# A change to a kernel

A Trainium2 kernel in Tile for eight cores. Each change is traced through the code before it is run; then its result is given, and at the end why.

## The inputs

From the reference program:

~~~python
D_MODEL = 1024
BATCH = 1
SEQ = 2048
DEPTH = 2
DEC_BATCH = 1
DEC_SEQ = 512
PAST_LEN = 128
HEAD_DIM = 64
N_HEADS = D_MODEL // HEAD_DIM
N_KV_HEADS = N_HEADS // 4
GROUP = N_HEADS // N_KV_HEADS
ATTN_WIDTH = N_HEADS * HEAD_DIM
KV_WIDTH = N_KV_HEADS * HEAD_DIM
ATTN_IN_WIDTH = 2 * ATTN_WIDTH + 2 * KV_WIDTH
WINDOW = 128
BLOCK = 128
NUM_BUCKETS = 32
MAX_DISTANCE = 128
N_FGROUPS = 4
FGROUP_CH = D_MODEL // N_FGROUPS
FOURIER_WIDTH = D_MODEL
RMS_EPS = 1e-6
N_MIXERS = 2
N_ATTN_LAYERS = (DEPTH + 1) // 2
N_FOURIER_LAYERS = DEPTH // 2
kernel_name = "hybrid_window_gqa_fnet_encoder"
_drawn_inputs = setup_float32
def setup_float32(seed: int = 0) -> dict:
    key = jax.random.key(0)
    ks = jax.random.split(key, 12)
    f32 = jnp.float32
    return {
        "x_prompt": jax.random.normal(ks[0], (BATCH, SEQ, D_MODEL), f32),
        "x_sample": jax.random.normal(ks[1], (DEC_BATCH, DEC_SEQ, D_MODEL), f32),
        "rel_bias": 0.5 * jax.random.normal(ks[2], (NUM_BUCKETS, N_HEADS), f32),
        "attn_norm": 1.0 + 0.02 * jax.random.normal(ks[3], (N_ATTN_LAYERS, D_MODEL), f32),
        "attn_w_in": jax.random.normal(ks[4], (N_ATTN_LAYERS, D_MODEL, ATTN_IN_WIDTH), f32) * D_MODEL ** -0.5,
        "attn_w_out": jax.random.normal(ks[5], (N_ATTN_LAYERS, ATTN_WIDTH, D_MODEL), f32) * ATTN_WIDTH ** -0.5,
        "attn_sink": 0.5 * jax.random.normal(ks[6], (N_ATTN_LAYERS, N_HEADS), f32),
        "fourier_norm": 1.0 + 0.02 * jax.random.normal(ks[7], (N_FOURIER_LAYERS, D_MODEL), f32),
        "fourier_w_gate": jax.random.normal(ks[8], (N_FOURIER_LAYERS, D_MODEL, FOURIER_WIDTH), f32) * D_MODEL ** -0.5,
        "fourier_w_out": jax.random.normal(ks[9], (N_FOURIER_LAYERS, FOURIER_WIDTH, D_MODEL), f32) * FOURIER_WIDTH ** -0.5,
        "final_norm": 1.0 + 0.02 * jax.random.normal(ks[10], (D_MODEL,), f32),
    }
def setup_float32(seed=0):
    import zlib
    import numpy as np
    out = dict(_drawn_inputs(seed))
    spreads = {}
    factors = {'attn_norm': 8.0, 'attn_sink': 8.0, 'fourier_norm': 36.032, 'final_norm': 8.532}
    for name, (base, spread) in spreads.items():
        noise = np.random.default_rng([zlib.crc32(name.encode()), seed]).standard_normal(out[name].shape)
        drawn = base * np.exp(spread * noise) if base else spread * noise
        out[name] = __import__('jax').numpy.asarray(drawn.astype(out[name].dtype))
    for name, factor in factors.items():
        out[name] = (out[name] * factor).astype(out[name].dtype)
    return out
def setup_inputs():
    return {k: jnp.asarray(v).astype(jnp.bfloat16) for k, v in setup_float32(0).items()}
~~~

## The kernel

This version passes the check below.

~~~python
import functools
import math
from contextlib import ExitStack
import ml_dtypes
import numpy as np
from concourse import bass, mybir
from concourse.kernels.custom_comms.operand import DstId, remote_transfer
from concourse.libnrt import (
    TRN2_NUM_CORES_PER_NODE,
    PhysicalAddress,
    get_dma_mask_from_physical,
    logical_to_physical_core_id,
)
AF = mybir.ActivationFunctionType
ALU = mybir.AluOpType
BF = mybir.dt.bfloat16
F16 = mybir.dt.float16
F32 = mybir.dt.float32
GROUP = [list(range(8))]
BIG = 1e30
def input_shard_spec():
    rows = (None, ("core_a", "core_b", "hbm"), None)
    return {"x_prompt": rows, "x_sample": rows}
@functools.cache
def _physical(node_parity):
    return tuple(logical_to_physical_core_id(lg, node_parity, trn_type="TRN2") for lg in range(TRN2_NUM_CORES_PER_NODE))
@functools.cache
def _route(node_parity, phys, to_rank_of):
    table = _physical(node_parity)
    logical = table.index(phys)
    rank = logical % 8
    dst = table[logical - rank + to_rank_of % 8]
    pa = PhysicalAddress.from_phys(dst)
    return DstId(rid=pa.rid, pnc=pa.pnc), get_dma_mask_from_physical(phys, dst)
def _rank(node_parity, phys):
    return _physical(node_parity).index(phys) % 8
def _some(mask, n, turn):
    bits = [e for e in range(16) if mask >> e & 1]
    bits = bits[-n:] if turn % 2 else bits[:n]
    return sum(1 << e for e in bits)
def _bucket(rel):
    half = 16
    n = -rel
    ret = (n < 0).astype(np.int32) * half
    n = np.abs(n)
    max_exact = half // 2
    large = max_exact + (
        np.log(np.maximum(n, 1) / max_exact) / math.log(128 / max_exact) * (half - max_exact)
    ).astype(np.int32)
    large = np.minimum(large, half - 1)
    return ret + np.where(n < max_exact, n, large)
def _constants():
    c = {}
    rel = np.arange(512) - 127 - 128
    hot = np.zeros((33, 512))
    inside = np.abs(rel) <= 128
    bucket = _bucket(rel)
    hot[bucket[inside], np.nonzero(inside)[0]] = -1.0
    hot[32, ~inside] = BIG
    c["hot"] = hot.astype(ml_dtypes.bfloat16)
    tab = np.zeros((8, 322))
    tab[0, 320] = BIG
    tab[7, 321] = BIG
    for r in range(8):
        pos = 64 * (r - 2) + np.arange(320)
        tab[r, :320][(pos < 0) | (pos >= 512)] = BIG
    c["tab"] = tab.astype(ml_dtypes.bfloat16)
    c["idn"] = np.eye(128).astype(np.float16)
    eye = np.eye(128)
    c["flip"] = np.stack([eye[::-1], np.kron(np.eye(2), np.eye(64)[::-1])], 1).astype(ml_dtypes.bfloat16)
    ch = np.arange(256)[:, None]
    w = []
    for lo in (0, 64):
        k = np.arange(lo, lo + 65)[None, :]
        w += [np.cos(2 * np.pi * ch * k / 256) * 2, np.sin(2 * np.pi * ch * k / 256) * 2]
    w = np.concatenate(w, 1).reshape(2, 128, 260).transpose(1, 0, 2)
    c["cdft"] = np.ascontiguousarray(w).astype(np.float16)
    def seq(S, parts, nrt):
        r = np.arange(S // 4)[:, None]
        m = np.arange(S // 4)[None, :]
        out = []
        for n1 in range(4):
            th = 2 * np.pi * ((r * (4 * m + n1)) % S) / S
            out += [np.cos(th), -np.sin(th)]
        a = np.stack(out) / math.sqrt(S)
        a = a.reshape(4, 2, nrt, parts, S // 4).transpose(3, 0, 1, 2, 4)
        return np.ascontiguousarray(a).astype(np.float16)
    c["sdp"] = seq(2048, 128, 4)
    c["sds"] = seq(512, 64, 2)
    return c
def kernel(tc, ins, outs):
    nc = tc.nc
    C = {k: nc.inline_tensor(v, name="c_" + k) for k, v in _constants().items()}
    win = ins["attn_w_in"][0].rearrange("(kt p) n -> p kt n", p=128)
    TT = [(0, 128), (1, 128), (2, 64)]
    with ExitStack() as ctx:
        enter = ctx.enter_context
        sb = enter(tc.tile_pool(name="sb", bufs=1))
        wk = enter(tc.tile_pool(name="wk", bufs=5))
        ps = enter(tc.tile_pool(name="ps", bufs=1, space=bass.MemoryType.PSUM))
        c1 = ExitStack()
        l1 = c1.enter_context(tc.tile_pool(name="l1", bufs=1))
        pid = nc.gpsimd.partition_id()
        NB = {"s": 4, "t": 2, "p": 2}
        rr = [0]
        def psum(shape, dt=F32, tag=None):
            if tag is None:
                tag = "spst"[rr[0] % 4]
                rr[0] += 1
            return ps.tile(shape, dt, name="ps_" + tag, tag=tag, bufs=NB[tag])
        def w16(shape, name, dt=BF):
            return wk.tile(shape, dt, name=name, tag="w16")
        def evac(out, in_, eng):
            if eng == "v":
                nc.vector.tensor_copy(out, in_)
            else:
                nc.scalar.copy(out, in_)
        warm = l1.tile([128, 512], BF, name="warm")
        nc.vector.memset(warm[:], 0.0)
        eps = sb.tile([128, 1], F32, name="eps")
        nc.vector.memset(eps[:], 1024e-6)
        one = sb.tile([128, 2], F32, name="one")
        nc.vector.memset(one[:], 1.0)
        def table(func):
            nc.scalar.activation(one[:, 1:2], one[:, 0:1], func)
        table(AF.Sqrt)
        ones = sb.tile([128, 128], BF, name="ones")
        nc.vector.memset(ones[:], 1.0)
        wp = psum([128, 512], tag="p")
        for _ in range(14):
            nc.tensor.matmul(wp[:], lhsT=warm[:, 0:128], rhs=warm[:], start=True, stop=True)
        xt = l1.tile([128, 3, 1024], BF, name="xt")
        xp = ins["x_prompt"][0].rearrange("(t p) d -> p t d", p=128)
        idf = sb.tile([128, 128], F16, name="idf")
        gin = l1.tile([16, 128], BF, name="gin")
        wkv = l1.tile([128, 8, 512], BF, name="wkv")
        nc.sync.dma_start(out=xt[:, 0], in_=xp[:, 0])
        nc.scalar.dma_start(out=idf[:], in_=C["idn"][:])
        nc.scalar.dma_start(out=gin[0:8], in_=ins["attn_norm"][0].rearrange("(k p) -> k p", p=128))
        nc.scalar.dma_start(out=gin[8:16], in_=ins["fourier_norm"][0].rearrange("(k p) -> k p", p=128))
        nc.sync.dma_start(out=xt[:, 1], in_=xp[:, 1])
        nc.sync.dma_start(out=xt[0:64, 2], in_=ins["x_sample"][0])
        nc.sync.dma_start(out=wkv[:, 0:4], in_=win[:, 0:4, 1024:1536])
        nc.sync.dma_start(out=wkv[:, 4:8], in_=win[:, 4:8, 1024:1536])
        wrb = l1.tile([33, 16], BF, name="wrb")
        nc.scalar.dma_start(out=wrb[0:32], in_=ins["rel_bias"][:, :])
        hot = l1.tile([33, 512], BF, name="hot")
        nc.scalar.dma_start(out=hot[:], in_=C["hot"][:])
        msk = l1.tile([128, 322], BF, name="msk")
        nc.gpsimd.dma_start(out=msk[:], in_=C["tab"][bass.ds(pid, 1), :].partition_broadcast(128))
        wg = w16([128, 8, 1024], "wg")
        for c in range(2):
            nc.sync.dma_start(out=wg[:, :, c * 512:c * 512 + 512], in_=win[:, :, 1536 + c * 512:2048 + c * 512])
        wq = w16([128, 8, 1024], "wq")
        for c in range(2):
            nc.sync.dma_start(out=wq[:, :, c * 512:c * 512 + 512], in_=win[:, :, c * 512:c * 512 + 512])
        sink = l1.tile([128, 16], BF, name="sink")
        nc.scalar.dma_start(out=sink[:], in_=ins["attn_sink"][0:1, :].partition_broadcast(128))
        sinks = l1.tile([128, 8], BF, name="sinks")
        sk = ins["attn_sink"][0:1, :].rearrange("o (k x h) -> o k x h", k=2, x=2)
        for x in range(2):
            for k in range(2):
                nc.scalar.dma_start(out=sinks[x * 64:(x + 1) * 64, k * 4:k * 4 + 4],
                                    in_=sk[0:1, k, x, :].partition_broadcast(64))
        flip = l1.tile([128, 2, 128], BF, name="flip")
        nc.scalar.dma_start(out=flip[:], in_=C["flip"][:])
        cdft = sb.tile([128, 2, 260], F16, name="cdft")
        nc.scalar.dma_start(out=cdft[:], in_=C["cdft"][:])
        gfb = sb.tile([128, 1024], BF, name="gfb")
        nc.scalar.dma_start(out=gfb[:], in_=ins["final_norm"].rearrange("(o d) -> o d", o=1).partition_broadcast(128))
        idb = sb.tile([128, 128], BF, name="idb")
        nc.vector.tensor_copy(idb[:], idf[:])
        gT = sb.tile([128, 16], F32, name="gT")
        gT32 = sb.tile([128, 8], F32, name="gT32")
        hT = l1.tile([128, 8, 320], F16, name="hT", tag="hT")
        ss = sb.tile([128, 3], F32, name="ss")
        inv = sb.tile([128, 3], F32, name="inv")
        for t, n in TT:
            sqj = l1.tile([128, 1024], BF, name="sqj", bufs=1)
            h0 = l1.tile([128, 1024], F16, name="h0", bufs=2)
            if t == 1:
                nc.vector.tensor_tensor_reduce(out=sqj[0:n], in0=xt[0:n, t], in1=xt[0:n, t], scale=1.0, scalar=0.0,
                                               op0=ALU.mult, op1=ALU.add, accum_out=ss[0:n, t:t + 1])
            else:
                nc.scalar.activation(sqj[0:n], xt[0:n, t], AF.Square, accum_out=ss[0:n, t:t + 1])
            nc.scalar.activation(inv[0:n, t:t + 1], ss[0:n, t:t + 1], AF.Sqrt, bias=eps[0:n])
            nc.vector.reciprocal(inv[0:n, t:t + 1], inv[0:n, t:t + 1])
            nc.vector.tensor_scalar(h0[0:n], xt[0:n, t], inv[0:n, t:t + 1], None, op0=ALU.mult)
            if t == 0:
                gp = psum([128, 16], BF, tag="t")
                nc.tensor.transpose(gp[:], gin[:], idb[0:16, 0:16])
                nc.vector.tensor_copy(gT[:], gp[:])
                nc.vector.tensor_scalar(gT32[:], gT[:, 0:8], 32.0, None, op0=ALU.mult)
            tp = psum([128, 8, 128], F16)
            for kt in range(8):
                nc.tensor.transpose(tp[:, kt, 0:n], h0[0:n, kt * 128:kt * 128 + 128], idf[0:n, 0:n])
            nc.vector.tensor_tensor(hT[:, :, t * 128:t * 128 + n], tp[:, :, 0:n],
                                    gT32[:].unsqueeze(2).to_broadcast([128, 8, n]), op=ALU.mult)
        kl = l1.tile([128, 2, 320], F16, name="kl")
        for kp in range(2):
            p = psum([128, 320])
            for kt in range(8):
                nc.tensor.matmul(p[:], lhsT=wkv[:, kt, kp * 128:kp * 128 + 128], rhs=hT[:, kt, :],
                                 start=kt == 0, stop=kt == 7)
            evac(kl[:, kp], p[:], "s")
        Vw = l1.tile([128, 4, 256], BF, name="Vw")
        Vs = l1.tile([128, 3, 256], BF, name="Vs")
        vl = l1.tile([128, 768], BF, name="vl")
        for t, n in TT:
            p = psum([128, 256])
            for kt in range(8):
                if t < 2:
                    nc.tensor.matmul(p[:], lhsT=hT[:, kt, t * 128:t * 128 + n], rhs=wkv[:, kt, 256:512],
                                     start=kt == 0, stop=kt == 7)
                else:
                    for e in range(2):
                        nc.tensor.matmul(p[e * 64:e * 64 + 64], lhsT=hT[:, kt, 256:320], rhs=wkv[:, kt, 256:512],
                                         start=kt == 0, stop=kt == 7)
            evac(vl[:, t * 256:t * 256 + 256], p[:], "v")
        GK = w16([128, 8, 2, 320], "GK", F16)
        GV = w16([128, 8, 768], "GV")
        with tc.collective(replica_groups=GROUP, shared_outs=[GK[:], GV[:]], sems=2) as cc:
            a = cc.remote_dma_broadcast_einops(GK[:].rearrange("p r k n -> p r (k n)"), kl[:].rearrange("p k n -> p (k n)"),
                                               remote_sem=cc.sems[0], repeat="R p f -> S p R f")
            b = cc.remote_dma_broadcast_einops(GV[:], vl[:], remote_sem=cc.sems[1], repeat="R p f -> S p R f")
            cc.wait_inc(cc.sems[0], a, acquire=[GK[:]])
            cc.wait_inc(cc.sems[1], b, acquire=[GV[:]])
        kTw = l1.tile([128, 2, 512], F16, name="kTw")
        kTs = l1.tile([128, 2, 5, 64], F16, name="kTs")
        def nb(d):
            return bass.ds((pid + d) % 8, 1)
        nc.vector.tensor_copy(kTw[:, :, 128:384], kl[:, :, 0:256])
        nc.vector.tensor_copy(kTs[:, :, 2], kl[:, :, 256:320])
        nc.vector.tensor_copy(Vw[:, 1:3].rearrange("p b n -> p (b n)"), vl[:, 0:512])
        nc.vector.tensor_copy(Vs[0:64, 1], vl[0:64, 512:768])
        nc.gpsimd.tensor_copy(kTw[:, :, 0:128], GK[:, nb(7), :, 128:256].rearrange("p o k n -> p (o k) n"))
        nc.gpsimd.tensor_copy(kTw[:, :, 384:512], GK[:, nb(1), :, 0:128].rearrange("p o k n -> p (o k) n"))
        nc.gpsimd.tensor_copy(Vw[:, 0], GV[:, nb(7), 256:512].rearrange("p o n -> p (o n)"))
        nc.gpsimd.tensor_copy(Vw[:, 3], GV[:, nb(1), 0:256].rearrange("p o n -> p (o n)"))
        for ch, d in ((0, 6), (1, 7), (3, 1), (4, 2)):
            nc.gpsimd.tensor_copy(kTs[:, :, ch], GK[:, nb(d), :, 256:320].rearrange("p o k n -> p (o k) n"))
            rows = slice((ch % 2) * 64, (ch % 2) * 64 + 64)
            nc.gpsimd.tensor_copy(Vs[rows, ch // 2], GV[rows, nb(d), 512:768].rearrange("p o n -> p (o n)"))
        nsk = l1.tile([128, 16], F32, name="nsk")
        nc.vector.tensor_scalar(nsk[:], sink[:], -1.0, None, op0=ALU.mult)
        nsks = l1.tile([128, 8], F32, name="nsks")
        nc.vector.tensor_scalar(nsks[:], sinks[:], -1.0, None, op0=ALU.mult)
        nc.vector.memset(wrb[32:33], 1.0)
        lp = psum([16, 512])
        nc.tensor.matmul(lp[:], lhsT=wrb[:], rhs=hot[:], start=True, stop=True)
        line = l1.tile([16, 512], BF, name="line")
        nc.vector.tensor_copy(line[:], lp[:])
        lined = nc.dram_tensor("lined", [16, 512], BF)
        nc.scalar.dma_start(out=lined[:], in_=line[:])
        tabp = l1.tile([128, 16, 5, 128], BF, name="tabp")
        def toep(h0, hn, j0, jn, qn):
            base = lined[h0:h0 + hn, :]
            return bass.AP(tensor=base.tensor, offset=base.offset + 128 - qn + j0, ap=[[1, qn], [512, hn], [1, jn]])
        nc.sync.dma_start(out=tabp[:, :, 1:4].rearrange("p h c j -> p h (c j)"), in_=toep(0, 16, 0, 384, 128))
        tabs = l1.tile([128, 8, 320], BF, name="tabs")
        for x in range(2):
            for k in range(2):
                nc.sync.dma_start(out=tabs[x * 64:x * 64 + 64, k * 4:k * 4 + 4], in_=toep(k * 8 + x * 4, 4, 0, 320, 64))
        edge = l1.tile([128, 2], F32, name="edge")
        nc.vector.tensor_copy(edge[:], msk[:, 320:322])
        wo = w16([128, 8, 1024], "wo")
        nc.sync.dma_start(out=wo[:], in_=ins["attn_w_out"][0].rearrange("(kt p) n -> p kt n", p=128))
        def finish_tables():
            nc.vector.tensor_copy(tabp[:, :, 0], tabp[:, :, 1])
            nc.vector.tensor_scalar(tabp[:, :, 1], tabp[:, :, 1], edge[:, 0:1], None, op0=ALU.add)
            nc.vector.tensor_scalar(tabp[:, :, 4], tabp[:, :, 3], edge[:, 1:2], None, op0=ALU.add)
            nc.vector.tensor_tensor(tabs[:], tabs[:], msk[:, 0:320].unsqueeze(1).to_broadcast([128, 8, 320]), op=ALU.add)
        table(AF.Silu)
        sg = l1.tile([128, 8, 320], BF, name="sg")
        for i in range(8):
            p = psum([128, 320])
            for kt in range(8):
                nc.tensor.matmul(p[:], lhsT=wg[:, kt, i * 128:i * 128 + 128], rhs=hT[:, kt, :],
                                 start=kt == 0, stop=kt == 7)
            nc.scalar.activation(sg[:, i], p[:], AF.Silu)
        table(AF.Exp)
        finish_tables()
        qT = l1.tile([128, 8, 256], F16, name="qT")
        qz = l1.tile([128, 8, 128], F16, name="qz")
        nc.gpsimd.memset(qz[:], 0.0)
        def project_q(i):
            kp, h = i // 4, i % 4
            p = psum([128, 320], tag="p")
            for kt in range(8):
                for x in range(2):
                    hd = kp * 8 + x * 4 + h
                    nc.tensor.matmul(p[x * 64:x * 64 + 64], lhsT=wq[:, kt, hd * 64:hd * 64 + 64], rhs=hT[:, kt, :],
                                     start=kt == 0, stop=kt == 7)
            nc.scalar.activation(qT[:, i, :].rearrange("p (b q) -> p b q", b=2),
                                 p[:, 0:256].rearrange("p (b q) -> p b q", b=2)[:, :, ::-1], AF.Copy, scale=-0.125)
            for x in range(2):
                nc.vector.tensor_scalar(qz[x * 64:x * 64 + 64, i, x * 64:x * 64 + 64],
                                        p[x * 64:x * 64 + 64, 256:320][:, ::-1], -0.125, None, op0=ALU.mult)
        og_box = []
        class Group:
            pass
        def scores(g):
            g.pr = [psum([128, 384], tag="s") for _ in range(4)]
            for k in range(4):
                if g.b < 2:
                    i, x = g.kp * 4 + 2 * g.hh + k // 2, k % 2
                    rows = slice(x * 64, x * 64 + 64)
                    nc.tensor.matmul(g.pr[k][:], lhsT=qT[rows, i, g.b * 128:g.b * 128 + 128],
                                     rhs=kTw[rows, g.kp, g.b * 128:g.b * 128 + 384], start=True, stop=True)
                else:
                    nc.tensor.matmul(g.pr[k][:, 0:320], lhsT=qz[:, g.kp * 4 + k],
                                     rhs=kTs[:, g.kp].rearrange("p c k -> p (c k)"), start=True, stop=True)
        def softmax(g):
            n = 384 if g.b < 2 else 320
            s = l1.tile([128, 4, 388], F32, name="s", bufs=2)
            g.P = l1.tile([128, 4, 388], BF, name="P", bufs=2)
            neg = l1.tile([128, 4], F32, name="neg", bufs=3)
            g.sm = l1.tile([128, 4], F32, name="sm", bufs=3)
            if g.b < 2:
                sc = nsk[:].rearrange("p (k x h) -> p k h x", k=2, x=2)[:, g.kp, 2 * g.hh:2 * g.hh + 2]
                nc.gpsimd.tensor_copy(s[:, :, n:n + 1].rearrange("p (h x) o -> p h (x o)", x=2), sc)
            else:
                nc.gpsimd.tensor_copy(s[:, :, n:n + 1], nsks[:, g.kp * 4:g.kp * 4 + 4].unsqueeze(2))
            for k in range(4):
                if g.b < 2:
                    hd = g.kp * 8 + (k % 2) * 4 + 2 * g.hh + k // 2
                    nc.vector.tensor_tensor_reduce(
                        out=s[:, k, 0:384].rearrange("p (c k) -> p c k", k=128),
                        in0=g.pr[k][:].rearrange("p (c k) -> p c k", k=128),
                        in1=tabp[:, hd, 1:4] if g.b == 0 else tabp[:, hd, 0::2], scale=1.0,
                        scalar=nsk[:, hd:hd + 1], op0=ALU.add, op1=ALU.min, accum_out=neg[:, k:k + 1])
                else:
                    i = g.kp * 4 + k
                    nc.vector.tensor_tensor_reduce(out=s[:, k, 0:320], in0=g.pr[k][:, 0:320], in1=tabs[:, i], scale=1.0,
                                                   scalar=nsks[:, i:i + 1], op0=ALU.add, op1=ALU.min,
                                                   accum_out=neg[:, k:k + 1])
                nc.scalar.activation(g.P[:, k, 0:n + 1], s[:, k, 0:n + 1], AF.Exp, bias=neg[:, k:k + 1], scale=-1.0,
                                     accum_out=g.sm[:, k:k + 1])
        def norm(g):
            g.D = l1.tile([128, 4, 128], BF, name="D", bufs=2)
            nc.vector.reciprocal(g.sm[:], g.sm[:])
            fl = flip[:, 0 if g.b < 2 else 1]
            nc.gpsimd.tensor_tensor(g.D[:], fl.unsqueeze(1).to_broadcast([128, 4, 128]),
                                    g.sm[:].unsqueeze(2).to_broadcast([128, 4, 128]), op=ALU.mult)
        def transposes(g):
            g.PT = l1.tile([128, 3, 4, 128], BF, name="PT", bufs=2)
            for kb in range(3):
                m = 64 if g.b == 2 and kb == 2 else 128
                tp = psum([128, 4, 128], tag="t")
                for k in range(4):
                    nc.tensor.matmul(tp[0:m, k], lhsT=g.P[:, k, kb * 128:kb * 128 + m], rhs=g.D[:, k],
                                     start=True, stop=True)
                evac(g.PT[0:m, kb], tp[0:m], "v" if kb == 1 else "s")
        def values(g):
            n = 128 if g.b < 2 else 64
            g.o = psum([128, 2, 128], tag="p")
            for x in range(2):
                kv = 2 * g.kp + x
                for kb in range(3):
                    for e in range(2):
                        out = g.o[e * 64:e * 64 + 64, x]
                        if g.b < 2:
                            nc.tensor.matmul(out, lhsT=Vw[:, g.b + kb, kv * 64:kv * 64 + 64], rhs=g.PT[:, kb, 2 * e + x],
                                             start=kb == 0, stop=kb == 2)
                        else:
                            m = 64 if kb == 2 else 128
                            nc.tensor.matmul(out, lhsT=Vs[0:m, kb, kv * 64:kv * 64 + 64],
                                             rhs=g.PT[0:m, kb, e::2, x * 64:x * 64 + 64],
                                             start=kb == 0, stop=kb == 2)
        def gated(g):
            og = og_box[0]
            if g.b < 2:
                cols = slice(g.b * 128, g.b * 128 + 128)
                v = lambda t: t[:, g.kp * 4 + g.hh:g.kp * 4 + g.hh + 3:2, cols]
                nc.vector.tensor_tensor(v(og), g.o[:], v(sg), op=ALU.mult)
            else:
                v = lambda t: t[:, g.kp * 4:g.kp * 4 + 4, 256:320]
                nc.vector.tensor_tensor(v(og), g.o[:].rearrange("p x (h q) -> p (x h) q", h=2), v(sg), op=ALU.mult)
        groups = []
        for kp in range(2):
            for b, hh in ((0, 0), (0, 1), (1, 0), (1, 1), (2, 0)):
                g = Group()
                g.b, g.kp, g.hh = b, kp, hh
                groups.append(g)
        fill = {0: [2, 3], 1: [4], 2: [5], 3: [6], 4: [7]}
        project_q(0)
        project_q(1)
        og = l1.tile([128, 8, 320], BF, name="og")
        og_box.append(og)
        scores(groups[0])
        softmax(groups[0])
        for k in range(len(groups) + 1):
            if k >= 1:
                transposes(groups[k - 1])
            for i in fill.get(k, ()):
                project_q(i)
            if k + 1 < len(groups):
                scores(groups[k + 1])
            if k >= 1:
                values(groups[k - 1])
            if k < len(groups):
                norm(groups[k])
            if k >= 1:
                gated(groups[k - 1])
            if k + 1 < len(groups):
                softmax(groups[k + 1])
        wg2 = w16([128, 8, 4, 4, 64], "wg2")
        g2s = ins["fourier_w_gate"][0].rearrange("(kt p) (g x c) -> p kt g x c", p=128, g=4, x=4)
        for kt in range(8):
            nc.sync.dma_start(out=wg2[:, kt, :, 0], in_=g2s[:, kt, :, 0])
            nc.sync.dma_start(out=wg2[:, kt, :, 1], in_=g2s[:, kt, :, 3])
            nc.sync.dma_start(out=wg2[:, kt, :, 2:4], in_=g2s[:, kt, :, 1:3])
        sdpt = [w16([128, 2, 2, 4, 512], "sdp%d" % i, F16) for i in range(2)]
        for i in range(2):
            nc.sync.dma_start(out=sdpt[i][:], in_=C["sdp"][:, i::2])
        wo2 = w16([128, 8, 1024], "wo2")
        o2s = ins["fourier_w_out"][0].rearrange("(g x c) n -> c g x n", g=4, x=4)
        o2d = wo2[:].rearrange("p (g e) n -> p g e n", e=2)
        nc.sync.dma_start(out=o2d[0:64, :, 0], in_=o2s[:, :, 0])
        nc.sync.dma_start(out=o2d[64:128, :, 0], in_=o2s[:, :, 3])
        nc.sync.dma_start(out=o2d[0:64, :, 1], in_=o2s[:, :, 1])
        nc.sync.dma_start(out=o2d[64:128, :, 1], in_=o2s[:, :, 2])
        x1 = sb.tile([128, 8, 320], BF, name="x1")
        xg = sb.tile([128, 8, 320], BF, name="xg")
        table(AF.Sqrt)
        sst = psum([128, 4], tag="t")
        def sums(mo, sq):
            for t, n in (TT[0], TT[2], TT[1]):
                nc.tensor.matmul(sst[0:n, t:t + 1], lhsT=sq[:, t * 128:t * 128 + n], rhs=ones[:, 0:1],
                                 start=mo == 0 and t == 0, stop=mo == 7 and t == 1)
        prev = None
        for mo in range(8):
            p = psum([128, 320], tag="sp"[mo % 2])
            for kt in range(8):
                nc.tensor.matmul(p[:], lhsT=wo[:, kt, mo * 128:mo * 128 + 128], rhs=og[:, kt, :], start=kt == 0, stop=False)
            for t, n in TT:
                nc.tensor.matmul(p[:, t * 128:t * 128 + n], lhsT=xt[0:n, t, mo * 128:mo * 128 + 128], rhs=idb[0:n, 0:n],
                                 start=False, stop=t == 2)
            sq = l1.tile([128, 320], BF, name="sq", bufs=2)
            nc.scalar.activation(sq[:], p[:], AF.Square)
            nc.scalar.activation(xg[:, mo], p[:], AF.Copy, scale=gT[:, 8 + mo:9 + mo])
            nc.vector.tensor_copy(x1[:, mo], p[:])
            if prev is not None:
                sums(*prev)
            prev = (mo, sq)
        sums(*prev)
        invt = sb.tile([128, 4], F32, name="invt")
        nc.vector.memset(invt[:], 1.0)
        nc.scalar.activation(invt[:, 0:2], sst[:, 0:2], AF.Sqrt, bias=eps[:])
        nc.scalar.activation(invt[0:64, 2:3], sst[0:64, 2:3], AF.Sqrt, bias=eps[0:64])
        nc.vector.reciprocal(invt[:], invt[:])
        table(AF.Silu)
        invd = sb.tile([128, 3, 128], BF, name="invd")
        for t, n in TT:
            nc.vector.tensor_scalar(invd[0:n, t, 0:n], idb[0:n, 0:n], invt[0:n, t:t + 1], None, op0=ALU.mult)
        invB = sb.tile([128, 320], BF, name="invB")
        c1.close()
        l2 = enter(tc.tile_pool(name="l2", bufs=1))
        s1p = l2.tile([128, 8, 2, 130], BF, name="s1p")
        s1s = l2.tile([64, 8, 130], BF, name="s1s")
        for t, n in (TT[2], TT[0], TT[1]):
            for g in range(4):
                p = psum([128, 260])
                for k in range(2):
                    nc.tensor.matmul(p[0:n], lhsT=xg[:, 2 * g + k, t * 128:t * 128 + n], rhs=cdft[:, k],
                                     start=k == 0, stop=k == 1)
                pv = p[0:n].rearrange("p (e f) -> p e f", e=2)
                dst = s1p[:, 2 * g:2 * g + 2, t] if t < 2 else s1s[:, 2 * g:2 * g + 2]
                if g % 2:
                    nc.vector.tensor_scalar(dst, pv, invt[0:n, t:t + 1], None, op0=ALU.mult)
                else:
                    nc.scalar.activation(dst, pv, AF.Copy, scale=invt[0:n, t:t + 1])
        h2 = l2.tile([128, 8, 320], BF, name="h2")
        p = psum([128, 320], tag="t")
        for t, n in TT:
            nc.tensor.matmul(p[:, t * 128:t * 128 + n], lhsT=ones[0:n], rhs=invd[0:n, t, 0:n], start=True, stop=True)
        nc.scalar.copy(invB[:], p[:])
        for kt in range(8):
            nc.vector.tensor_tensor(h2[:, kt], xg[:, kt], invB[:], op=ALU.mult)
        sds = l2.tile([64, 4, 2, 2, 128], F16, name="sds")
        nc.scalar.dma_start(out=sds[:], in_=C["sds"][:])
        d1p = l2.tile([128, 8, 2, 130], BF, name="d1p")
        d1s = l2.tile([64, 8, 130], BF, name="d1s")
        with tc.collective(replica_groups=GROUP, shared_outs=[d1p[:], d1s[:]], sems=2) as cc:
            b = cc.remote_dma_broadcast_einops(d1s[:], s1s[:], remote_sem=cc.sems[1], rearrange="R p S f -> S p R f")
            a = cc.remote_dma_broadcast_einops(d1p[:].rearrange("p r t f -> p r (t f)"),
                                               s1p[:].rearrange("p r t f -> p r (t f)"),
                                               remote_sem=cc.sems[0], rearrange="R p S f -> S p R f")
            cc.wait_inc(cc.sems[1], b, acquire=[d1s[:]])
            cc.wait_inc(cc.sems[0], a, acquire=[d1p[:]])
        sg2 = l2.tile([128, 8, 320], BF, name="sg2")
        for R in range(8):
            p = psum([128, 320])
            g, e = R // 2, R % 2
            for kt in range(8):
                nc.tensor.matmul(p[:], lhsT=wg2[:, kt, g, 2 * e:2 * e + 2].rearrange("p x c -> p (x c)"), rhs=h2[:, kt, :],
                                 start=kt == 0, stop=kt == 7)
            nc.scalar.activation(sg2[:, R], p[:], AF.Silu, scale=32.0)
        table(AF.Sqrt)
        def butterflies(d, n, rt, name):
            y = l2.tile([n, 4, rt, 130], BF, name="y" + name)
            nc.vector.tensor_tensor(y[:, 0], d[0], d[2], op=ALU.add)
            nc.vector.tensor_tensor(y[:, 2], d[1], d[3], op=ALU.add)
            nc.vector.tensor_tensor(y[:, 1], d[0], d[2], op=ALU.subtract)
            nc.vector.tensor_tensor(y[:, 3], d[1], d[3], op=ALU.subtract)
            T = l2.tile([n, 4, 2, rt, 128], BF, name="T" + name)
            def a(i, r):
                return y[:, i, :, 64:0:-1] if r else y[:, i, :, 0:64]
            def b(i, r):
                return y[:, i, :, 129:65:-1] if r else y[:, i, :, 65:129]
            def neg(o, u, v):
                nc.vector.scalar_tensor_tensor(o, u, -1.0, v, op0=ALU.mult, op1=ALU.subtract)
            def tt(o, u, v, op):
                nc.vector.tensor_tensor(o, u, v, op=op)
            lo, hi = slice(0, 64), slice(64, 128)
            add, sub = ALU.add, ALU.subtract
            tt(T[:, 0, 0, :, lo], a(0, 0), a(2, 0), add)
            tt(T[:, 0, 0, :, hi], a(0, 1), a(2, 1), add)
            tt(T[:, 0, 1, :, lo], b(0, 0), b(2, 0), add)
            neg(T[:, 0, 1, :, hi], b(0, 1), b(2, 1))
            tt(T[:, 2, 0, :, lo], a(0, 0), a(2, 0), sub)
            tt(T[:, 2, 0, :, hi], a(0, 1), a(2, 1), sub)
            tt(T[:, 2, 1, :, lo], b(0, 0), b(2, 0), sub)
            tt(T[:, 2, 1, :, hi], b(2, 1), b(0, 1), sub)
            tt(T[:, 1, 0, :, lo], a(1, 0), b(3, 0), sub)
            tt(T[:, 1, 0, :, hi], a(1, 1), b(3, 1), add)
            tt(T[:, 1, 1, :, lo], a(3, 0), b(1, 0), add)
            tt(T[:, 1, 1, :, hi], a(3, 1), b(1, 1), sub)
            tt(T[:, 3, 0, :, lo], a(1, 0), b(3, 0), add)
            tt(T[:, 3, 0, :, hi], a(1, 1), b(3, 1), sub)
            tt(T[:, 3, 1, :, lo], b(1, 0), a(3, 0), sub)
            neg(T[:, 3, 1, :, hi], b(1, 1), a(3, 1))
            return T
        def seqdft(T, rt, const_of, M, dst):
            dv = dst[:].rearrange("p j (m f) -> p j m f", f=4)
            for n1 in (0, 2, 1, 3):
                p = psum([128, M])
                for ab in range(2):
                    for r in range(rt):
                        nc.tensor.matmul(p[:], lhsT=T[:, n1, ab, r], rhs=const_of(n1, ab, r),
                                         start=ab == 0 and r == 0, stop=ab == 1 and r == rt - 1)
                evac(dv[:, :, :, n1], p[:].rearrange("p (j m) -> p j m", j=8), "s" if n1 % 2 else "v")
        s2p = l2.tile([128, 8, 256], BF, name="s2p")
        s2s = l2.tile([128, 8, 64], BF, name="s2s")
        d2p = l2.tile([128, 8, 256], BF, name="d2p")
        d2s = l2.tile([128, 8, 64], BF, name="d2s")
        u = l2.tile([128, 8, 320], BF, name="u")
        dqs = d1s[:].rearrange("p (q e) f -> p q e f", q=4)
        Ts = butterflies([dqs[:, q] for q in range(4)], 64, 2, "s")
        seqdft(Ts, 2, lambda n1, ab, r: sds[:, n1, ab, r], 128, s2s)
        with tc.collective(replica_groups=GROUP, shared_outs=[d2s[:]], sems=1) as cc:
            b = cc.remote_dma_broadcast_einops(d2s[:], s2s[:], remote_sem=cc.sems[0], rearrange="R p S f -> S p R f")
            cc.wait_inc(cc.sems[0], b, acquire=[d2s[:]])
        dq = d1p[:].rearrange("p (q r) t f -> p q (r t) f", q=4)
        Tp = butterflies([dq[:, q] for q in range(4)], 128, 4, "p")
        seqdft(Tp, 4, lambda n1, ab, r: sdpt[n1 % 2][:, n1 // 2, ab, r], 512, s2p)
        with tc.collective(replica_groups=GROUP, shared_outs=[d2p[:]], sems=1) as cc:
            a = cc.remote_dma_broadcast_einops(d2p[:], s2p[:], remote_sem=cc.sems[0], rearrange="R p S f -> S p R f")
            cc.wait_inc(cc.sems[0], a, acquire=[d2p[:]])
        fo = l2.tile([128, 3, 1024], BF, name="fo")
        ss2 = l2.tile([128, 3, 2], F32, name="ss2")
        inv2 = l2.tile([128, 3], F32, name="inv2")
        gf32 = l2.tile([128, 1024], BF, name="gf32")
        nc.vector.tensor_scalar(gf32[:], gfb[:], 32.0, None, op0=ALU.mult)
        def final(t, n):
            cols = slice(t * 128, t * 128 + n)
            nc.vector.tensor_tensor(u[:, :, cols], d2s[:] if t == 2 else d2p[:, :, cols], sg2[:, :, cols], op=ALU.mult)
            pp = []
            for hf in range(2):
                p = psum([128, 512])
                for R in range(8):
                    nc.tensor.matmul(p[0:n], lhsT=u[:, R, cols], rhs=wo2[:, R, hf * 512:hf * 512 + 512],
                                     start=R == 0, stop=False)
                for k in range(4):
                    nc.tensor.matmul(p[0:n, k * 128:k * 128 + 128], lhsT=x1[:, hf * 4 + k, cols], rhs=idb[:],
                                     start=False, stop=k == 3)
                sqj = l2.tile([128, 512], BF, name="sqj2", bufs=2)
                nc.scalar.activation(sqj[0:n], p[0:n], AF.Square, accum_out=ss2[0:n, t, hf:hf + 1])
                pp.append(p)
            nc.gpsimd.tensor_tensor(inv2[0:n, t:t + 1], ss2[0:n, t, 0:1], ss2[0:n, t, 1:2], op=ALU.add)
            nc.scalar.activation(inv2[0:n, t:t + 1], inv2[0:n, t:t + 1], AF.Sqrt, bias=eps[0:n])
            nc.vector.reciprocal(inv2[0:n, t:t + 1], inv2[0:n, t:t + 1])
            for hf in range(2):
                nc.vector.scalar_tensor_tensor(fo[0:n, t, hf * 512:hf * 512 + 512], pp[hf][0:n], inv2[0:n, t:t + 1],
                                               gf32[0:n, hf * 512:hf * 512 + 512], op0=ALU.mult, op1=ALU.mult)
        spid = nc.sync.partition_id()
        G = {t: w16([n, 8, 1024], "G%d" % t) for t, n in TT}
        def gather(cc, sem, t, n):
            for arm in tc.SwitchCoreId([mybir.EngineType.Pool], n=512):
                par, phys = arm.node_id_4 & 1, arm.pa.phys
                me = _rank(par, phys)
                to, mask = _route(par, phys, 0)
                cc.remote_dma_fused([
                    remote_transfer(dst_ids=[to], dma_engine_mask=_some(mask, 8, me), remote_sem=sem.sem,
                                    src=fo[0:n, t], dst=G[t][:, me])
                ])
                if me == 0:
                    cc.wait_inc(sem, 64, acquire=[G[t][:]])
            with tc.If(spid == 0):
                if t < 2:
                    nc.sync.dma_start(out=outs[0][0].rearrange("(r t p) d -> t p r d", r=8, t=2)[t], in_=G[t][:])
                else:
                    nc.sync.dma_start(out=outs[1][0].rearrange("(r p) d -> p r d", r=8), in_=G[t][:])
        with tc.collective(replica_groups=GROUP, shared_outs=[G[t][:] for t in range(3)], sems=3) as cc:
            for t, n in (TT[2], TT[0], TT[1]):
                final(t, n)
                gather(cc, cc.sems[t], t, n)
~~~

## The check

Each version is built for the chip and then run in the instruction-level simulator with its race detector on. The run must end, and the outputs must be finite and agree with the reference within bounds. A version can fail by a data race, a semaphore race, a deadlock, NaN or inf, wrong values, a read of memory that it has not written, or a refusal by the build. The simulator fills memory that was never written with NaN and refuses most reads of bytes that still belong to an earlier tile. Tile gives a tile its slot at its first write; tiles of one tag take their slots in the order in which the code first writes them, while other ready work may be reordered; a deadlock over slots is found when the kernel is built.

## Change 1, to the kernel above

~~~diff
--- before.py
+++ after.py
@@ -67,7 +67,7 @@
     c["tab"] = tab.astype(ml_dtypes.bfloat16)
     c["idn"] = np.eye(128).astype(np.float16)
     eye = np.eye(128)
-    c["flip"] = np.stack([eye[::-1], np.kron(np.eye(2), np.eye(64)[::-1])], 1).astype(ml_dtypes.bfloat16)
+    c["flip"] = (0.5 * np.stack([eye[::-1], np.kron(np.eye(2), np.eye(64)[::-1])], 1)).astype(ml_dtypes.bfloat16)
     ch = np.arange(256)[:, None]
     w = []
     for lo in (0, 64):
@@ -98,6 +98,8 @@
         sb = enter(tc.tile_pool(name="sb", bufs=1))
         wk = enter(tc.tile_pool(name="wk", bufs=5))
         ps = enter(tc.tile_pool(name="ps", bufs=1, space=bass.MemoryType.PSUM))
+        E = mybir.EngineType
+        enter(tc.manual_schedule(engines={E.PE, E.Activation, E.DVE, E.SP}))
         c1 = ExitStack()
         l1 = c1.enter_context(tc.tile_pool(name="l1", bufs=1))
         pid = nc.gpsimd.partition_id()
@@ -113,6 +115,8 @@
         def evac(out, in_, eng):
             if eng == "v":
                 nc.vector.tensor_copy(out, in_)
+            elif eng == "g":
+                nc.gpsimd.tensor_copy(out, in_)
             else:
                 nc.scalar.copy(out, in_)
         warm = l1.tile([128, 512], BF, name="warm")
@@ -134,7 +138,11 @@
         idf = sb.tile([128, 128], F16, name="idf")
         gin = l1.tile([16, 128], BF, name="gin")
         wkv = l1.tile([128, 8, 512], BF, name="wkv")
+        wrb = l1.tile([33, 16], BF, name="wrb")
+        hot = l1.tile([33, 512], BF, name="hot")
         nc.sync.dma_start(out=xt[:, 0], in_=xp[:, 0])
+        nc.scalar.dma_start(out=wrb[0:32], in_=ins["rel_bias"][:, :])
+        nc.scalar.dma_start(out=hot[:], in_=C["hot"][:])
         nc.scalar.dma_start(out=idf[:], in_=C["idn"][:])
         nc.scalar.dma_start(out=gin[0:8], in_=ins["attn_norm"][0].rearrange("(k p) -> k p", p=128))
         nc.scalar.dma_start(out=gin[8:16], in_=ins["fourier_norm"][0].rearrange("(k p) -> k p", p=128))
@@ -142,18 +150,11 @@
         nc.sync.dma_start(out=xt[0:64, 2], in_=ins["x_sample"][0])
         nc.sync.dma_start(out=wkv[:, 0:4], in_=win[:, 0:4, 1024:1536])
         nc.sync.dma_start(out=wkv[:, 4:8], in_=win[:, 4:8, 1024:1536])
-        wrb = l1.tile([33, 16], BF, name="wrb")
-        nc.scalar.dma_start(out=wrb[0:32], in_=ins["rel_bias"][:, :])
-        hot = l1.tile([33, 512], BF, name="hot")
-        nc.scalar.dma_start(out=hot[:], in_=C["hot"][:])
+        wq = w16([128, 8, 1024], "wq")
+        wg = w16([128, 8, 1024], "wg")
+        nc.sync.dma_start(out=wq[:, :, 0:512], in_=win[:, :, 0:512])
         msk = l1.tile([128, 322], BF, name="msk")
         nc.gpsimd.dma_start(out=msk[:], in_=C["tab"][bass.ds(pid, 1), :].partition_broadcast(128))
-        wg = w16([128, 8, 1024], "wg")
-        for c in range(2):
-            nc.sync.dma_start(out=wg[:, :, c * 512:c * 512 + 512], in_=win[:, :, 1536 + c * 512:2048 + c * 512])
-        wq = w16([128, 8, 1024], "wq")
-        for c in range(2):
-            nc.sync.dma_start(out=wq[:, :, c * 512:c * 512 + 512], in_=win[:, :, c * 512:c * 512 + 512])
         sink = l1.tile([128, 16], BF, name="sink")
         nc.scalar.dma_start(out=sink[:], in_=ins["attn_sink"][0:1, :].partition_broadcast(128))
         sinks = l1.tile([128, 8], BF, name="sinks")
@@ -165,24 +166,25 @@
         flip = l1.tile([128, 2, 128], BF, name="flip")
         nc.scalar.dma_start(out=flip[:], in_=C["flip"][:])
         cdft = sb.tile([128, 2, 260], F16, name="cdft")
-        nc.scalar.dma_start(out=cdft[:], in_=C["cdft"][:])
         gfb = sb.tile([128, 1024], BF, name="gfb")
-        nc.scalar.dma_start(out=gfb[:], in_=ins["final_norm"].rearrange("(o d) -> o d", o=1).partition_broadcast(128))
         idb = sb.tile([128, 128], BF, name="idb")
         nc.vector.tensor_copy(idb[:], idf[:])
         gT = sb.tile([128, 16], F32, name="gT")
-        gT32 = sb.tile([128, 8], F32, name="gT32")
+        gT32 = sb.tile([128, 8], BF, name="gT32")
+        nc.vector.memset(wrb[32:33], 1.0)
+        lp = psum([16, 512], tag="t")
+        nc.tensor.matmul(lp[:], lhsT=wrb[:], rhs=hot[:], start=True, stop=True)
+        line = l1.tile([16, 512], BF, name="line")
+        nc.vector.tensor_copy(line[:], lp[:])
+        lined = nc.dram_tensor("lined", [16, 512], BF)
+        nc.scalar.dma_start(out=lined[:], in_=line[:])
         hT = l1.tile([128, 8, 320], F16, name="hT", tag="hT")
         ss = sb.tile([128, 3], F32, name="ss")
         inv = sb.tile([128, 3], F32, name="inv")
         for t, n in TT:
             sqj = l1.tile([128, 1024], BF, name="sqj", bufs=1)
             h0 = l1.tile([128, 1024], F16, name="h0", bufs=2)
-            if t == 1:
-                nc.vector.tensor_tensor_reduce(out=sqj[0:n], in0=xt[0:n, t], in1=xt[0:n, t], scale=1.0, scalar=0.0,
-                                               op0=ALU.mult, op1=ALU.add, accum_out=ss[0:n, t:t + 1])
-            else:
-                nc.scalar.activation(sqj[0:n], xt[0:n, t], AF.Square, accum_out=ss[0:n, t:t + 1])
+            nc.scalar.activation(sqj[0:n], xt[0:n, t], AF.Square, accum_out=ss[0:n, t:t + 1])
             nc.scalar.activation(inv[0:n, t:t + 1], ss[0:n, t:t + 1], AF.Sqrt, bias=eps[0:n])
             nc.vector.reciprocal(inv[0:n, t:t + 1], inv[0:n, t:t + 1])
             nc.vector.tensor_scalar(h0[0:n], xt[0:n, t], inv[0:n, t:t + 1], None, op0=ALU.mult)
@@ -209,49 +211,47 @@
         for t, n in TT:
             p = psum([128, 256])
             for kt in range(8):
-                if t < 2:
-                    nc.tensor.matmul(p[:], lhsT=hT[:, kt, t * 128:t * 128 + n], rhs=wkv[:, kt, 256:512],
-                                     start=kt == 0, stop=kt == 7)
-                else:
-                    for e in range(2):
-                        nc.tensor.matmul(p[e * 64:e * 64 + 64], lhsT=hT[:, kt, 256:320], rhs=wkv[:, kt, 256:512],
-                                         start=kt == 0, stop=kt == 7)
-            evac(vl[:, t * 256:t * 256 + 256], p[:], "v")
-        GK = w16([128, 8, 2, 320], "GK", F16)
-        GV = w16([128, 8, 768], "GV")
-        with tc.collective(replica_groups=GROUP, shared_outs=[GK[:], GV[:]], sems=2) as cc:
-            a = cc.remote_dma_broadcast_einops(GK[:].rearrange("p r k n -> p r (k n)"), kl[:].rearrange("p k n -> p (k n)"),
-                                               remote_sem=cc.sems[0], repeat="R p f -> S p R f")
-            b = cc.remote_dma_broadcast_einops(GV[:], vl[:], remote_sem=cc.sems[1], repeat="R p f -> S p R f")
-            cc.wait_inc(cc.sems[0], a, acquire=[GK[:]])
-            cc.wait_inc(cc.sems[1], b, acquire=[GV[:]])
+                nc.tensor.matmul(p[0:n], lhsT=hT[:, kt, t * 128:t * 128 + n], rhs=wkv[:, kt, 256:512],
+                                 start=kt == 0, stop=kt == 7)
+            evac(vl[0:n, t * 256:t * 256 + 256], p[0:n], "v")
         kTw = l1.tile([128, 2, 512], F16, name="kTw")
         kTs = l1.tile([128, 2, 5, 64], F16, name="kTs")
-        def nb(d):
-            return bass.ds((pid + d) % 8, 1)
-        nc.vector.tensor_copy(kTw[:, :, 128:384], kl[:, :, 0:256])
-        nc.vector.tensor_copy(kTs[:, :, 2], kl[:, :, 256:320])
-        nc.vector.tensor_copy(Vw[:, 1:3].rearrange("p b n -> p (b n)"), vl[:, 0:512])
-        nc.vector.tensor_copy(Vs[0:64, 1], vl[0:64, 512:768])
-        nc.gpsimd.tensor_copy(kTw[:, :, 0:128], GK[:, nb(7), :, 128:256].rearrange("p o k n -> p (o k) n"))
-        nc.gpsimd.tensor_copy(kTw[:, :, 384:512], GK[:, nb(1), :, 0:128].rearrange("p o k n -> p (o k) n"))
-        nc.gpsimd.tensor_copy(Vw[:, 0], GV[:, nb(7), 256:512].rearrange("p o n -> p (o n)"))
-        nc.gpsimd.tensor_copy(Vw[:, 3], GV[:, nb(1), 0:256].rearrange("p o n -> p (o n)"))
-        for ch, d in ((0, 6), (1, 7), (3, 1), (4, 2)):
-            nc.gpsimd.tensor_copy(kTs[:, :, ch], GK[:, nb(d), :, 256:320].rearrange("p o k n -> p (o k) n"))
-            rows = slice((ch % 2) * 64, (ch % 2) * 64 + 64)
-            nc.gpsimd.tensor_copy(Vs[rows, ch // 2], GV[rows, nb(d), 512:768].rearrange("p o n -> p (o n)"))
+        moves = [
+            {1: [(kl[:, :, 128:256], kTw[:, :, 0:128]), (kl[:, :, 256:320], kTs[:, :, 1])],
+             -1: [(kl[:, :, 0:128], kTw[:, :, 384:512]), (kl[:, :, 256:320], kTs[:, :, 3])],
+             2: [(kl[:, :, 256:320], kTs[:, :, 0])],
+             -2: [(kl[:, :, 256:320], kTs[:, :, 4])]},
+            {1: [(vl[:, 256:512], Vw[:, 0]), (vl[0:64, 512:768], Vs[64:128, 0])],
+             -1: [(vl[:, 0:256], Vw[:, 3]), (vl[0:64, 512:768], Vs[64:128, 1])],
+             2: [(vl[0:64, 512:768], Vs[0:64, 0])],
+             -2: [(vl[0:64, 512:768], Vs[0:64, 2])]},
+        ]
+        with tc.collective(replica_groups=GROUP, shared_outs=[kTw[:], kTs[:], Vw[:], Vs[:]], sems=3) as cc:
+            passed = cc.remote_sem_update_broadcast(cc.sems[2]).ins
+            for arm in tc.SwitchCoreId([E.Pool], n=512):
+                par, phys = arm.node_id_4 & 1, arm.pa.phys
+                me = _rank(par, phys)
+                routes = {d: _route(par, phys, me + d) for d in (1, -1, 2, -2)}
+                masks, taken = {}, 0
+                for d in sorted(routes, key=lambda d: bin(routes[d][1]).count("1")):
+                    masks[d] = _some(routes[d][1] & ~taken, 4, 0)
+                    taken |= masks[d]
+                for kind in range(2):
+                    sends = []
+                    for d, pieces in moves[kind].items():
+                        to = routes[d][0]
+                        sends.append(bass.RemoteDMATransfer(
+                            dma_engine_mask=masks[d],
+                            pieces=[([src], [bass.Dst(dst, rid=to.rid, pnc=to.pnc, write_sem=cc.sems[kind].sem)])
+                                    for src, dst in pieces]))
+                    cc.remote_dma_fused(sends)
+            cc.wait_inc(cc.sems[0], 16, acquire=[kTw[:], kTs[:]])
+            cc.wait_inc(cc.sems[1], 16, acquire=[Vw[:], Vs[:]])
+            cc.wait_inc(cc.sems[2], passed.remote_sem_inc(), acquire=[kTw[:]])
         nsk = l1.tile([128, 16], F32, name="nsk")
         nc.vector.tensor_scalar(nsk[:], sink[:], -1.0, None, op0=ALU.mult)
         nsks = l1.tile([128, 8], F32, name="nsks")
         nc.vector.tensor_scalar(nsks[:], sinks[:], -1.0, None, op0=ALU.mult)
-        nc.vector.memset(wrb[32:33], 1.0)
-        lp = psum([16, 512])
-        nc.tensor.matmul(lp[:], lhsT=wrb[:], rhs=hot[:], start=True, stop=True)
-        line = l1.tile([16, 512], BF, name="line")
-        nc.vector.tensor_copy(line[:], lp[:])
-        lined = nc.dram_tensor("lined", [16, 512], BF)
-        nc.scalar.dma_start(out=lined[:], in_=line[:])
         tabp = l1.tile([128, 16, 5, 128], BF, name="tabp")
         def toep(h0, hn, j0, jn, qn):
             base = lined[h0:h0 + hn, :]
@@ -262,24 +262,30 @@
             for k in range(2):
                 nc.sync.dma_start(out=tabs[x * 64:x * 64 + 64, k * 4:k * 4 + 4], in_=toep(k * 8 + x * 4, 4, 0, 320, 64))
         edge = l1.tile([128, 2], F32, name="edge")
-        nc.vector.tensor_copy(edge[:], msk[:, 320:322])
+        nc.sync.dma_start(out=wg[:, :, 0:512], in_=win[:, :, 1536:2048])
+        nc.sync.dma_start(out=wq[:, :, 512:1024], in_=win[:, :, 512:1024])
+        nc.sync.dma_start(out=wg[:, :, 512:1024], in_=win[:, :, 2048:2560])
         wo = w16([128, 8, 1024], "wo")
         nc.sync.dma_start(out=wo[:], in_=ins["attn_w_out"][0].rearrange("(kt p) n -> p kt n", p=128))
         def finish_tables():
+            nc.vector.tensor_copy(edge[:], msk[:, 320:322])
             nc.vector.tensor_copy(tabp[:, :, 0], tabp[:, :, 1])
             nc.vector.tensor_scalar(tabp[:, :, 1], tabp[:, :, 1], edge[:, 0:1], None, op0=ALU.add)
             nc.vector.tensor_scalar(tabp[:, :, 4], tabp[:, :, 3], edge[:, 1:2], None, op0=ALU.add)
-            nc.vector.tensor_tensor(tabs[:], tabs[:], msk[:, 0:320].unsqueeze(1).to_broadcast([128, 8, 320]), op=ALU.add)
-        table(AF.Silu)
+            nc.gpsimd.tensor_tensor(tabs[:], tabs[:], msk[:, 0:320].unsqueeze(1).to_broadcast([128, 8, 320]), op=ALU.add)
+            nc.vector.tensor_copy(kTw[:, :, 128:384], kl[:, :, 0:256])
+            nc.gpsimd.tensor_copy(kTs[:, :, 2], kl[:, :, 256:320])
+            nc.gpsimd.tensor_copy(Vw[:, 1:3].rearrange("p b n -> p (b n)"), vl[:, 0:512])
+            nc.gpsimd.tensor_copy(Vs[0:64, 1], vl[0:64, 512:768])
         sg = l1.tile([128, 8, 320], BF, name="sg")
-        for i in range(8):
-            p = psum([128, 320])
+        def project_gate(i):
+            p = psum([128, 320], tag="p")
             for kt in range(8):
                 nc.tensor.matmul(p[:], lhsT=wg[:, kt, i * 128:i * 128 + 128], rhs=hT[:, kt, :],
                                  start=kt == 0, stop=kt == 7)
-            nc.scalar.activation(sg[:, i], p[:], AF.Silu)
-        table(AF.Exp)
-        finish_tables()
+            th = l1.tile([128, 320], BF, name="th", bufs=2)
+            nc.scalar.activation(th[:], p[:], AF.Tanh, scale=0.5)
+            nc.vector.scalar_tensor_tensor(sg[:, i], th[:], 1.0, p[:], op0=ALU.add, op1=ALU.mult)
         qT = l1.tile([128, 8, 256], F16, name="qT")
         qz = l1.tile([128, 8, 128], F16, name="qz")
         nc.gpsimd.memset(qz[:], 0.0)
@@ -350,7 +356,7 @@
                 for k in range(4):
                     nc.tensor.matmul(tp[0:m, k], lhsT=g.P[:, k, kb * 128:kb * 128 + m], rhs=g.D[:, k],
                                      start=True, stop=True)
-                evac(g.PT[0:m, kb], tp[0:m], "v" if kb == 1 else "s")
+                evac(g.PT[0:m, kb], tp[0:m], "sv"[kb] if kb < 2 else "sv"[g.turn % 2])
         def values(g):
             n = 128 if g.b < 2 else 64
             g.o = psum([128, 2, 128], tag="p")
@@ -382,9 +388,13 @@
                 g = Group()
                 g.b, g.kp, g.hh = b, kp, hh
                 groups.append(g)
-        fill = {0: [2, 3], 1: [4], 2: [5], 3: [6], 4: [7]}
-        project_q(0)
-        project_q(1)
+        for k, g in enumerate(groups):
+            g.turn = k
+        fill = {0: "g0 g2", 1: "g1 g3", 2: "q4 q5", 3: "q6 q7", 4: "g4 g6", 5: "g5 g7"}
+        table(AF.Exp)
+        for i in range(4):
+            project_q(i)
+        finish_tables()
         og = l1.tile([128, 8, 320], BF, name="og")
         og_box.append(og)
         scores(groups[0])
@@ -392,8 +402,8 @@
         for k in range(len(groups) + 1):
             if k >= 1:
                 transposes(groups[k - 1])
-            for i in fill.get(k, ()):
-                project_q(i)
+            for f in fill.get(k, "").split():
+                (project_q if f[0] == "q" else project_gate)(int(f[1]))
             if k + 1 < len(groups):
                 scores(groups[k + 1])
             if k >= 1:
@@ -404,6 +414,8 @@
                 gated(groups[k - 1])
             if k + 1 < len(groups):
                 softmax(groups[k + 1])
+        nc.sync.dma_start(out=cdft[:], in_=C["cdft"][:])
+        nc.sync.dma_start(out=gfb[:], in_=ins["final_norm"].rearrange("(o d) -> o d", o=1).partition_broadcast(128))
         wg2 = w16([128, 8, 4, 4, 64], "wg2")
         g2s = ins["fourier_w_gate"][0].rearrange("(kt p) (g x c) -> p kt g x c", p=128, g=4, x=4)
         for kt in range(8):
@@ -478,7 +490,7 @@
         for kt in range(8):
             nc.vector.tensor_tensor(h2[:, kt], xg[:, kt], invB[:], op=ALU.mult)
         sds = l2.tile([64, 4, 2, 2, 128], F16, name="sds")
-        nc.scalar.dma_start(out=sds[:], in_=C["sds"][:])
+        nc.sync.dma_start(out=sds[:], in_=C["sds"][:])
         d1p = l2.tile([128, 8, 2, 130], BF, name="d1p")
         d1s = l2.tile([64, 8, 130], BF, name="d1s")
         with tc.collective(replica_groups=GROUP, shared_outs=[d1p[:], d1s[:]], sems=2) as cc:
~~~

### Trace

1. The diff, in order.
 - `flip` is multiplied by 0.5.
 - `tc.manual_schedule` is entered for PE, Activation, DVE and SP.
 - `evac` gains a "g" arm.
 - `wrb`, `hot`, `lp`, `line` and `lined` move earlier, and `lp` takes tag "t".
 - `wq`/`wg` are created in swapped order, with their DMAs split into halves.
 - The `cdft`, `gfb` and `sds` loads move to SP.
 - `gT32` becomes BF, and the Square for t=1 moves to ScalarE.
 - The third V block fills only 64 rows of `vl`.
 - GK/GV give way to direct neighbour sends into `kTw`, `kTs`, `Vw`, `Vs` under three semaphores.
 - `finish_tables` takes over the local copies; two of its steps change engine.
 - Silu becomes Tanh plus one vector op, through new tile `th`.
 - `fill` interleaves gates with queries, and the evacuation of kb=2 alternates engines.

2. Gate arithmetic. `th = tanh(p/2)`, then `sg = (th + 1.0) * p`, which is 2·silu(p). `D` is `flip` times `1/sm`, so every transposed probability is halved, and `og = o * sg` is restored. `flip` is read only in `norm`. The vector op has one PSUM input (`p`) and one SBUF input (`th`), which respects the limit of one PSUM tensor input that the Trainium skill's PSUM page states. `th` in bf16 leaves an absolute error near 2^-9·|p| on negative gates, comparable to bf16 rounding of the positive ones. Tanh is in `exp_and_others`, by the Trainium skill's ScalarE page. The factor balances.

3. Does `gT32` in bf16 lose anything? `gin` is bf16, `gT` copies it, and multiplying by 32 only moves the exponent. It is exact.

4. The early `lp`. `wrb[0:32]` and `hot` come by DMA, and `nc.vector.memset(wrb[32:33], 1.0)` precedes the matmul. Its f32 [16,512] output is one bank of tag "t". The copy to `line` precedes `lined`'s DMA on the ACT queue, and `toep` reads `lined` later from SP. ACT stalls there on DVE, DVE on PE, and PE only on DMAs issued earlier. No cycle.

5. Weight slots. First writes of "w16" run wq, wg, wo, wg2, sdp0, and then sdp1, wo2, and the G tiles. Five slots: sdp1 waits for wq's last reader, `project_q(7)` at k=3; wo2 waits for wg's, `g7` at k=5. Both are earlier in PE order, and SP has already issued wq's and wg's second halves. Next, wo's, wg2's and sdp0's last readers free the slots of the G tiles. The `sds` load sits behind wo2 on SP, which needs only finished attention. The order closes.

6. Interleaving by hand.
 - Up front `project_q(0..3)` reads wq columns 0:512 (heads 0..7), the first loaded half.
 - k=0: g0,g2. k=1: g1,g3, then `gated(0)` reads sg 0,2.
 - k=2: q4,q5, and `gated(1)` reads 1,3. k=3: q6,q7.
 - k=4: g4,g6, then `scores(5)`, the first with kp=1, reads qT 4 and 5.
 - k=5: g5,g7, and `gated(4)` reads sg 0..3.
 - k=6: `gated(5)` reads 4,6. k=7: `gated(6)` reads 5,7. k=10: `gated(9)` reads 4..7.
 Every read follows its write.

7. Can fixed engine order deadlock over PSUM? Tag "p" has two slots. At k=1: g1, g3, then `values(0)`, which needs g1's bank back; its Tanh and vector op stand earlier in ACT and DVE order. `gated(0)` frees the output bank before k=2's allocations. Tag "s": `scores(2)` needs the four banks that `softmax(1)` read, at k=0. Tag "t": the third transpose needs the kb=0 evacuation by ACT, traced before it. Later `sst` keeps one "t" bank while "s" and "p" alternate. All releases precede in program order.

8. Neighbour geometry. A send with d=1 lands on a core whose left neighbour is the sender, replacing `nb(7)`: kl 128:256 to kTw 0:128, sample block to chunk 1, `Vs[64:128, 0]`. d=-1 replaces `nb(1)`: kTw 384:512, chunk 3, `Vs[64:128, 1]`. d=2 replaces `nb(6)`: chunk 0, `Vs[0:64, 0]`. d=-2 gives chunk 4, `Vs[0:64, 2]`. These match the removed copies. Wrapped ranks deliver finite data that `edge` and `msk` push away with BIG. `vl[64:128, 512:768]` is unwritten; every surviving read uses rows 0:64. `Vs[64:128, 2]` is unwritten, and `values` takes m=64 there. No unwritten read.

9. Local parts. `kTw[:, :, 128:384]` is copied by DVE, and `kTs` chunk 2, `Vw` 1:3 and `Vs[0:64, 1]` by Pool, before `scores(0)` is traced. DVE waits there for the collective, which needs `kl` and `vl`, evacuated earlier. Pool touches SBUF only. The `tabs` add is an SBUF operation too.

10. Semaphore counts. Each kind issues four transfers, each on `_some(routes[d][1] & ~taken, 4, 0)`, and waits 16. The printed gather uses 8 engines from 8 senders and waits 64, so one increment per engine. Four engines from each of four senders gives 16. Two questions remain. First, d=±1 carry two pieces with the same `write_sem`: an increment per piece would make 24. The printed lines give no rule; one completion per engine and transfer agrees with 16. Second, four disjoint sets of four need the masks to allow them: two identical eight-engine masks plus wider ones work, three identical ones would leave an empty set. The smallest-first sort addresses that, but the mask values are not printed. Each stays a risk rather than a finding.

11. `passed` broadcasts to sems[2] before the sends, and its wait uses its own reported `remote_sem_inc()`. It keeps a core from leaving before all have entered, which the removed all-to-all did implicitly. The three semaphores are separate, so no increment can meet another wait.

12. SBUF in bytes per partition: the l1 tiles, with `th` at 2×640, sum to 111452, the five weight slots to 81920, sb to 15636: 209008, about 209312 with 32-byte rounding, against about 208 KiB. It fits by about 3.5 KB.

13. Weighing. Order, slots, arithmetic and geometry close. The riskiest new access is the remote write into `kTw`/`Vw`, held by `cc.wait_inc(cc.sems[0], 16, ...)` and its twin; the count agrees with four senders on four engines. If it fails, a count mismatch as a hang or semaphore race is likeliest. The forecast is a pass.

Verdict before the run: it passes the check (chance of passing: 69 in 100).

### Result

The version was refused by the build.

~~~text
AssertionError: expected contiguous dims after the partition dim: ap=[[640, 128], [320, 2], [1, 128]]
~~~

## Trying a fix

The build wants each block that these `bass.RemoteDMATransfer` pieces send to be one contiguous run per partition. The message's 640 is the row of `kl` (2 × 320 elements), [320, 2] walks its two `k` planes, and [1, 128] is a 128-column window, so the operand is `kl[:, :, 128:256]` or `kl[:, :, 0:128]`. The direct sends in `moves` brought it in; the removed broadcast sent all of `kl`, which merges into 640 contiguous elements. The destinations `kTw[:, :, ...]` (plane step 512) and `kTs[:, :, c]` (plane step 320), and `kl[:, :, 256:320]`, have the same gap. The V pieces are already single runs of 256. A repair can name each plane separately at both ends. Splitting the pieces inside each transfer does so while keeping transfers, engine masks, layouts and the wait of 16 as they stand.

~~~diff
--- before.py
+++ after.py
@@ -218,8 +218,10 @@
         kTs = l1.tile([128, 2, 5, 64], F16, name="kTs")
         moves = [
-            {1: [(kl[:, :, 128:256], kTw[:, :, 0:128]), (kl[:, :, 256:320], kTs[:, :, 1])],
-             -1: [(kl[:, :, 0:128], kTw[:, :, 384:512]), (kl[:, :, 256:320], kTs[:, :, 3])],
-             2: [(kl[:, :, 256:320], kTs[:, :, 0])],
-             -2: [(kl[:, :, 256:320], kTs[:, :, 4])]},
+            {1: [(kl[:, k, 128:256], kTw[:, k, 0:128]) for k in range(2)]
+                + [(kl[:, k, 256:320], kTs[:, k, 1]) for k in range(2)],
+             -1: [(kl[:, k, 0:128], kTw[:, k, 384:512]) for k in range(2)]
+                + [(kl[:, k, 256:320], kTs[:, k, 3]) for k in range(2)],
+             2: [(kl[:, k, 256:320], kTs[:, k, 0]) for k in range(2)],
+             -2: [(kl[:, k, 256:320], kTs[:, k, 4]) for k in range(2)]},
             {1: [(vl[:, 256:512], Vw[:, 0]), (vl[0:64, 512:768], Vs[64:128, 0])],
              -1: [(vl[:, 0:256], Vw[:, 3]), (vl[0:64, 512:768], Vs[64:128, 1])],
~~~

Every K piece now has a partition dim and one unit-step run of 128 or 64 elements at both ends, like the V pieces. The K transfers grow to 4, 4, 2 and 2 pieces. If increments were counted per piece, the wait of 16 would be short, but the V sends carry that risk already. The engine masks and fixed engine order remain unproven because the build stopped first. A pass is somewhat likelier than not. Chance of passing: 66 in 100.

The patched version passed the check.

The patched version passed; it was not run on a chip. The run bears out the single-run K pieces and the wait of 16 with 12 of them. It does not show whether a destination alone would be refused, so "at both ends" goes beyond the message, although splitting both keeps their shapes matched. The patch cures the fault for the check. It adds no order and gives up nothing but more pieces per transfer.

## Why change 1 failed

The rule comes from the message: a piece of these remote sends must be contiguous after its partition dim. The message does not show whether a destination is held to it too. The d=1 piece is likely the one refused, as it stands first in `moves[0]`, and `moves[1]` comes later. Before the change, the strided slicing was left to `nc.gpsimd.tensor_copy` on the receiving core, after a send that was flat within each row.

On a chip. The build refuses this version, so no program exists and nothing reaches a chip.

The trace in hindsight. Step 8 is true as far as it goes, but it stopped short. It matched `nb(7)` with d=1 and checked source and destination ranges, but did not form the access patterns of the pieces handed to `bass.RemoteDMATransfer`. A slice that is legal for `tensor_copy` need not be legal for a remote send. The shape `[128, 2, 320]` beside a slice of its last dim gives the jump between planes at once.

Step 10 left two risks open. The patched version sends 4+4+2+2 = 12 pieces of kind 0 with the same masks and still waits 16, so increments are not per piece and the masks suffice there.

Step 11 is loose about `passed`: its `cc.wait_inc` executes nothing where it stands. This core's later accesses of `kTw` wait for the count, and so does the end of the kernel; that is what keeps a core from leaving early. Step 1 miscounted: four of the steps now in `finish_tables` change engine, the `tabs` add and the copies into `kTs`, `Vw` and `Vs`. The `wq` and `wg` loads were also in halves before; the change reorders the halves. Step 4 said that PE waits only on DMAs, but the `lp` matmul also waits for the DVE memset of `wrb[32:33]`; there is still no cycle.

To carry over. When a whole-row remote send becomes sends of slices, write out each piece's access pattern on both sides from its tile's shape: a partial slice of the last dim under a middle dim of more than one element is not contiguous, and `bass.RemoteDMATransfer` pieces like these are then refused.
